# A change to a kernel

A Trainium2 kernel in raw Bass. Each change is traced through the code before it is run; then its result is given, and at the end why.

## The inputs

From the reference program:

~~~python
D_MODEL = 1024
BATCH = 1
SEQ = 256
DEPTH = 2
HGRN_HEADS = 4
HGRN_DIM = 128
HGRN_WIDTH = HGRN_HEADS * HGRN_DIM
RET_HEADS = 4
RET_DIM = 128
RET_WIDTH = RET_HEADS * RET_DIM
SWA_Q_HEADS = 8
SWA_KV_HEADS = 2
SWA_DIM = 64
SWA_Q_WIDTH = SWA_Q_HEADS * SWA_DIM
SWA_KV_WIDTH = SWA_KV_HEADS * SWA_DIM
WINDOW = 128
SWA_BLOCK = 128
N_BRANCHES = 3
CHUNK = 64
ROPE_THETA = 10000.0
N_MEM = 256
X_HEADS = 4
X_DIM = D_MODEL // X_HEADS
PEER_HEADS = 8
PEER_N_KEYS = 128
PEER_N_EXPERTS = PEER_N_KEYS * PEER_N_KEYS
PEER_TOPK = 16
PEER_QDIM = 256
PEER_HALF = PEER_QDIM // 2
PEER_TOK_BLOCK = 128
EPS = 1e-6
NEG_BIG = -1e30
TINY = 1e-30
IN_SIZES = (HGRN_WIDTH,) * 4 + (RET_WIDTH,) * 4 + (SWA_Q_WIDTH, SWA_KV_WIDTH, SWA_KV_WIDTH, N_BRANCHES * D_MODEL)
IN_COLS = int(sum(IN_SIZES))
IN_SPLITS = tuple(int(c) for c in np.cumsum(IN_SIZES)[:-1])
kernel_name = 'hybrid_hgrn2_retnet_swa_peer'
_drawn_inputs = setup_inputs
def setup_inputs(seed: int = 0) -> dict:
    key = jax.random.key(seed)
    ks = jax.random.split(key, 24)
    f32 = jnp.float32
    nrm = lambda k, shape, scale: jax.random.normal(k, shape, f32) * scale
    gain = lambda k, shape: 1.0 + 0.02 * jax.random.normal(k, shape, f32)
    offset = jax.random.randint(ks[2], (BATCH, 1), 0, 4096, dtype=jnp.int32)
    positions = offset + jnp.arange(SEQ, dtype=jnp.int32)[None, :]
    return {
        'x': nrm(ks[0], (BATCH, SEQ, D_MODEL), 1.0),
        'mem': nrm(ks[1], (BATCH, N_MEM, D_MODEL), 1.0),
        'positions': positions,
        'ln_mix': gain(ks[3], (DEPTH, D_MODEL)),
        'w_in': nrm(ks[4], (DEPTH, D_MODEL, IN_COLS), D_MODEL ** -0.5),
        'lb_param': nrm(ks[5], (DEPTH, HGRN_WIDTH), 1.0),
        'hgrn_norm': gain(ks[6], (DEPTH, HGRN_WIDTH)),
        'swa_sinks': nrm(ks[7], (DEPTH, SWA_Q_HEADS), 0.5),
        'w_br_hgrn': nrm(ks[8], (DEPTH, HGRN_WIDTH, D_MODEL), HGRN_WIDTH ** -0.5),
        'w_br_ret': nrm(ks[9], (DEPTH, RET_WIDTH, D_MODEL), RET_WIDTH ** -0.5),
        'w_br_swa': nrm(ks[10], (DEPTH, SWA_Q_WIDTH, D_MODEL), SWA_Q_WIDTH ** -0.5),
        'w_out': nrm(ks[11], (DEPTH, D_MODEL, D_MODEL), D_MODEL ** -0.5),
        'ln_xq': gain(ks[12], (DEPTH, D_MODEL)),
        'ln_xkv': gain(ks[13], (DEPTH, D_MODEL)),
        'w_xq': nrm(ks[14], (DEPTH, D_MODEL, D_MODEL), D_MODEL ** -0.5),
        'w_xk': nrm(ks[15], (DEPTH, D_MODEL, D_MODEL), D_MODEL ** -0.5),
        'w_xv': nrm(ks[16], (DEPTH, D_MODEL, D_MODEL), D_MODEL ** -0.5),
        'w_xo': nrm(ks[17], (DEPTH, D_MODEL, D_MODEL), D_MODEL ** -0.5),
        'ln_ffn': gain(ks[18], (DEPTH, D_MODEL)),
        'peer_wq': nrm(ks[19], (DEPTH, D_MODEL, PEER_HEADS * PEER_QDIM), D_MODEL ** -0.5),
        'peer_keys': nrm(ks[20], (DEPTH, 2, PEER_HEADS, PEER_N_KEYS, PEER_HALF), PEER_HALF ** -0.5),
        'peer_u': nrm(ks[21], (DEPTH, PEER_N_EXPERTS, D_MODEL), D_MODEL ** -0.5),
        'peer_v': nrm(ks[22], (DEPTH, PEER_N_EXPERTS, D_MODEL), PEER_HEADS ** -0.5),
        'ln_final': gain(ks[23], (D_MODEL,)),
    }
def setup_inputs(seed=0):
    import zlib
    import numpy as np
    out = dict(_drawn_inputs(seed))
    spreads = {}
    factors = {'swa_sinks': 4.165, 'ln_xq': 3.651, 'ln_xkv': 3.042, 'ln_final': 2.904}
    for name, (base, spread) in spreads.items():
        noise = np.random.default_rng([zlib.crc32(name.encode()), seed]).standard_normal(out[name].shape)
        drawn = base * np.exp(spread * noise) if base else spread * noise
        out[name] = jnp.asarray(drawn.astype(out[name].dtype))
    for name, factor in factors.items():
        out[name] = (out[name] * factor).astype(out[name].dtype)
    return out
~~~

## The kernel

This version passes the check below. Parts that the changes do not touch are left out, as marked.

~~~python
from contextlib import ExitStack
import numpy as np
import concourse.bass as bass
from concourse import mybir
ALU = mybir.AluOpType
ACT = mybir.ActivationFunctionType
AX = mybir.AxisListType
F32 = mybir.dt.float32
F32R = mybir.dt.float32r
BF16 = mybir.dt.bfloat16
I32 = mybir.dt.int32
U32 = mybir.dt.uint32
P = 128
D = 1024
KC = D // P
T = 256
NT = T // P
DEPTH = 2
# ... lines 19 to 21 left out
HEADS = 4
SWA_DIM = 64
# ... lines 24 to 27 left out
NK = 128
SLOTS = 4
AHEAD = 96
BATCH = 4
# ... lines 32 to 42 left out
G_RQ, G_RK, G_RV, G_RG, G_SQ, G_SKV, G_HF, G_HQ, G_HI, G_HG = range(10)
# ... lines 44 to 53 left out
GROUPS = G_TAIL + N_TAIL
T_RQ, T_RV, T_RG, T_SQ, T_SKV, T_HF, T_HQ, T_HI, T_HG, T_GATE = 0, 8, 10, 14, 18, 20, 24, 28, 30, 34
# ... lines 56 to 59 left out
SQUARES = KC + KC + KC // 2
GATES_OF = (0, KC, 2 * KC)
HALF, QUARTER = 64, 32
RET_HALF = P // 2
LEVELS = (0, 1, 2, 4, 8, 16, 32, 64, 128)
def lay_constants():
# ... lines 66 to 71 left out
    def rotation(dim):
        r = np.zeros((P, P), f)
        for p in range(P):
            half = (p % dim) < dim // 2
# ... lines 76 to 101 left out
def build(nc, a):
    ctx = ExitStack()
    with ctx:
# ... lines 105 to 107 left out
        def sem(name):
            if name not in sems:
                sems[name] = ctx.enter_context(nc.semaphore(name))
            return sems[name]
        x = sb("x", [P, KC, T])
        ring = sb("ring", [P, SLOTS, D])
        w_hi = sb("w_hi", [P, SLOTS, D], F32R)
        w_lo = sb("w_lo", [P, SLOTS, D], F32R)
        h_r = sb("h_r", [P, 2, KC, T], F32R)
        with nc.sbuf_tensor("o_r", [P, 6144], F32R) as o_r:
# ... lines 118 to 120 left out
        ident = sb("ident", [P, P])
        iota = sb("iota", [P, P], BF16)
        iota_f = sb("iota_f", [P, P])
        ones = sb("ones", [P, P])
# ... lines 125 to 131 left out
        low = sb("low", [P, HEADS])
        oml = sb("oml", [P, HEADS])
        eps_pair = sb("eps", [P, 2])
        eps, spare = eps_pair[:, 0:1], eps_pair[:, 1:2]
        rinv = sb("rinv", [P, T])
# ... lines 137 to 144 left out
        def part(at, *shape, dt=F32, of=arena):
            n = int(np.prod(shape)) // (2 if dt is BF16 else 1)
            v = of[:, at:at + n]
            if of is arena and dt is not F32:
                v = v.bitcast(dt)
            if len(shape) == 1:
                return v
            names = "abcd"[:len(shape)]
            return v.rearrange(f"p ({' '.join(names)}) -> p {' '.join(names)}",
                               **{k: n for k, n in zip(names, shape)})
# ... lines 155 to 194 left out
        square = part(14592, KC, T)
# ... lines 196 to 224 left out
        y_rows = part(0, NT, D)
# ... lines 226 to 233 left out
        u_r = [part(0, KC, T, of=o_r), part(2048, KC, T, of=o_r)]
        v_r = [part(6144, KC, T, of=arena_r), part(8192, KC, T, of=arena_r)]
        hr = [h_r[:, 0], h_r[:, 1]]
        gated_r = [part(0, 2, T, of=o_r), part(512, 2, T, of=o_r)]
        bank = ctx.enter_context(nc.psum_tensor("banks", [P, 8, 512], F32))
# ... lines 239 to 259 left out
        def tile_out(n):
            return bank[:, 4 + n % 2, 0:T]
# ... lines 262 to 265 left out
            return bank[:, 2 + i % 2, 0:4 * n].rearrange("p (j b m) -> p j b m", j=HEADS * NT, m=LEVELS[i])
        def level_rows(i):
            n = max(2 * LEVELS[i], QUARTER)
# ... lines 269 to 274 stand in the diff
            return pview(6 - 4 * parity, 2, "p (t u b) -> p t u b", t=BATCH, u=2)
        def batches_of(q):
            n = BATCHES // MIXED
# ... lines 278 to 282 left out
        def loaded(eng, g, s):
            eng.wait_ge(sem(f"slot{s}_loaded"), (g + 1) * 16)
        def used(eng, g, s):
            eng.wait_ge(sem(f"slot{s}_used"), g + 2)
        block = ctx.enter_context(nc.Block())
        @block.sync
        def _(sp):
            sp.dma_start(lbp, a["lb"]).then_inc(sem("lb_loaded"), 16)
            sp.dma_start(smalls[:, :, :], a["small"]).then_inc(sem("small_loaded"), 16)
            def load(g, s):
                sp.dma_start(ring[:, s, :], a["stream"][bass.ds(g * SLOTS + s, 1)].rearrange("a p n -> (a p) n")
                             ).then_inc(sem(f"slot{s}_loaded"), 16)
# ... lines 295 to 298 left out
            for dst, src in ((freq[:, :], a["c_freq"]), (ident[:, :], a["c_ident"]), (iota_f[:, :], a["c_iota"])):
                sp.dma_start(dst, src).then_inc(sem("consts"), 16)
            load(0, 2)
            load(0, 3)
            def refill(g, s):
                sp.wait_ge(sem(f"low{s}"), g)
                load(g, s)
            for l in range(DEPTH):
                def gate_tile(j, parity):
                    sp.wait_ge(sem("multiplied"), l * NK + j * GB - GB)
                    sp.dma_start(gate_tiles[:, parity], a["gates"][:, :, bass.ds(j * GB, GB), :].rearrange("c p b t -> p c b t")
                                 ).then_inc(sem(f"gate{parity}_loaded"), 16)
# ... lines 311 to 315 left out
                for parity in range(2):
                    sp.wait_ge(sem(f"gates_kept{parity}"), l * 128 + 144)
# ... lines 318 to 348 left out
            for t, half, made, at in ((0, 0, "final", 1), (0, 1, "final", 2), (1, 0, "final_act", 1), (1, 1, "final", 3)):
                sp.wait_ge(sem(made), at)
# ... lines 351 to 354 left out
        N_CONST = 3 * 16
        @block.gpsimd
        def _(pool):
            def low_part(g, s):
                pool.wait_ge(sem(f"high{s}"), g + 1)
# ... lines 360 to 365 stand in the diff
                            low_part(l * GROUPS + g, s)
        @block.tensor
        def _(pe):
# ... lines 369 to 372 left out
            for s in range(SLOTS):
                pe.sem_inc(sem(f"slot{s}_used"), 1)
            def rms_sums(src, chunks, ready, at, out):
                pe.wait_ge(ready, at)
# ... lines 377 to 393 stand in the diff
                pe.matmul(bank[:, 6, 0:T], ones[:, :], square[:, 0, :], start=True, stop=True).then_inc(sem("summed"), 1)
            for l in range(DEPTH):
                def ev(name, n=1, per=1):
                    pe.wait_ge(sem(name), l * per + n)
                def settle():
                    pe.sem_inc(sem("pe_settled"), 1)
                def wait_tile(g, s):
                    pe.wait_ge(sem(f"low{s}"), l * GROUPS + g + 1)
                def bank_free(n):
                    pe.wait_ge(sem("bank_free"), l * TILES + n + 1)
                def all_free(n):
                    pe.wait_ge(sem("bank_free"), l * TILES + n + 2)
                def product3(out, lhs, rhs, first, last):
                    pe.matmul(out, lhs[0], rhs[0], start=first, stop=False)
                    pe.matmul(out, lhs[0], rhs[1], start=False, stop=False)
# ... lines 409 to 415 stand in the diff
                        if norm is not None:
                            ev("p_ready", norm * SLOTS + k // 2 + 1, 3 * SLOTS)
                        if parts:
# ... lines 419 to 425 stand in the diff
                        if pairs and k % 2 == 0:
                            ev(pairs, k // 2 + 1, KC // 2)
                        hi, lo = weights(s, k)
                        pe.matmul(wide_out(s), hi, src[:, :, k, :], start=(k == 0), stop=False)
                        m = pe.matmul(tile_out(s), lo, src[:, 0, k, :], start=False, stop=(k == KC - 1))
                    return m
                def wide_tile(g, s, n, src, pairs=None):
                    wait_tile(g, s)
                    bank_free(n)
                    wide_chunks(s, src, range(KC), pairs).then_inc(sem(f"slot{s}_used"), 1)
                def token_group(g, n, src):
                    for s in range(SLOTS):
                        wait_tile(g, s)
                        for t in range(NT):
# ... lines 440 to 445 left out
                            if t:
                                m.then_inc(sem(f"slot{s}_used"), 1)
                            elif s == SLOTS - 1:
                                m.then_inc(sem("token_half"), 1)
                def group(g, n, tile, src):
                    for s in range(SLOTS):
                        tile(g, s, n + s, src)
                def groups(g0, count, n0, tile, src):
# ... lines 454 to 465 stand in the diff
                group(G_RG, T_RG, feature_tile, hr)
                ev("ret_roped")
                for pair in range(HEADS // 2):
# ... lines 469 to 479 left out
                for s in range(2, SLOTS):
                    wait_tile(G_SKV, s)
                    pe.sem_inc(sem(f"slot{s}_used"), 1)
# ... lines 483 to 486 left out
                def weighted(values, scores, out0):
                    for hd in range(HEADS):
                        o = pview(out0, 2, "p (h t) -> p h t", h=HEADS)[:, hd, :]
                        v = values[:, :, hd * P:(hd + 1) * P]
                        first, across, second = scores(hd)
# ... lines 492 to 542 left out
                if l == 0:
                    rms_sums(square, KC, sem("mem_squared"), 1, bank[:, 6, 0:T]).then_inc(sem("mem_summed"), 1)
# ... lines 545 to 601 left out
                def branch_group(b):
# ... lines 603 to 605 left out
                    for s in range(SLOTS):
# ... lines 607 to 612 left out
                        m.then_inc(sem(f"slot{s}_used"), 1)
# ... lines 614 to 623 left out
                for s, chunks in ((0, range(KC - 2)), (1, range(KC - 2)), (0, range(KC - 2, KC)), (1, range(KC - 2, KC))):
# ... lines 625 to 628 left out
                    if KC - 1 in chunks:
                        m.then_inc(sem(f"slot{s}_used"), 1)
# ... lines 631 to 672 left out
                def key_scores(i, r):
                    pe.wait_ge(sem("bank_free"), l * TILES + T_WQ + (i * 2 + r + 1) * SLOTS + 2)
# ... lines 675 to 684 left out
                for i in range(2):
                    for r in range(2):
                        for k in range(SLOTS):
                            first = (i, r) == (0, 0)
                            feature_tile(G_WQ + i * 2 + r, k, T_WQ + (i * 2 + r) * SLOTS + k, v_r if first else hr,
                                         norm=2 if (i, r, k) == (0, 1, 0) else None, parts="v_ready" if first and k == 0 else None)
# ... lines 691 to 697 left out
                def up(g, s, b, parity):
                    wait_tile(g, s)
                    pe.wait_ge(sem("up_free"), l * NK + b + 1)
                    for k in range(KC):
                        m = product3(tile_out(parity), weights(s, k), [v[:, k, :] for v in hr], k == 0, k == KC - 1)
                    m.then_inc(sem(f"slot{s}_used"), 1)
                def up_wide(g, s, b, parity):
                    wait_tile(g, s)
                    pe.wait_ge(sem("up_free"), l * NK + b + 1)
# ... lines 707 to 710 left out
                    m.then_inc(sem(f"slot{s}_used"), 1)
# ... lines 712 to 743 left out
                ev("spread_free", BATCHES + 2, BATCHES)
                if l + 1 == DEPTH:
                    for t in range(NT):
# ... lines 747 to 760 stand in the diff
                    pe.wait_ge(sem("gated"), l * NK + n + 1)
                    down_part(s, parity, 0, first).then_inc(sem("down_half"), 1)
                    down_part(s, parity, 1, first).then_inc(sem(f"slot{s}_used"), 1)
                def main(i, first):
                    for r in range(2):
                        up_wide(G_MAIN + i, 2 * r, AHEAD + i * 2 + r, r)
                        down(G_MAIN + i, 2 * r + 1, i * 2 + r, r, first and r == 0)
                settle()
                main(0, l + 1 < DEPTH)
                with pe.Fori(1, N_MAIN) as i:
                    main(i, False)
                settle()
                with pe.Fori(0, N_TAIL - 1) as i:
                    for s in range(SLOTS):
# ... lines 775 to 797 stand in the diff
                loaded(act, g, s)
                act.activation(w_hi[:, s, :], ring[:, s, :], ACT.Copy).then_inc(sem(f"high{s}"), 1)
            act.sem_inc(sem("bank_free"), 2)
# ... lines 801 to 804 left out
            for parity in range(2):
                act.sem_inc(sem(f"gates_kept{parity}"), 16)
# ... lines 807 to 809 left out
            def squares(b):
                act.activation(square[:, 2 * b:2 * b + 2, :], x[:, 2 * b:2 * b + 2, :], ACT.Square
                               ).then_inc(sem("squared"), 1)
            def unscaled_high(b, gain):
                for k in (2 * b, 2 * b + 1):
                    act.activation(u_r[0][:, k, :], x[:, k, :], ACT.Copy, scale=gain[:, k:k + 1]).then_inc(sem("u_high"), 1)
            high_part(0, 0)
            act.wait_ge(sem("small_loaded"), 16)
# ... lines 818 to 827 stand in the diff
                act.activation(rinv[:, :], bank[:, b, 0:T], ACT.Sqrt, bias=eps[:, :], scale=1.0 / D
                               ).then_inc(sem("rooted"), 1)
            for l in range(DEPTH):
                def ev(name, n=1, per=1):
                    act.wait_ge(sem(name), l * per + n)
                def copied(n):
                    act.wait_ge(sem("bank_free"), l * TILES + n + 2)
                def split_next(g, s):
                    used(act, l * GROUPS + g, s)
                    high_part(l * GROUPS + g + 1, s)
                def parts(src, dst, made, at, per, done):
                    ev(made, at, per)
                    act.activation(dst, src, ACT.Copy).then_inc(sem(done), 1)
                def pair_high(n, b):
                    parts(pair_of(b), hr[0][:, 2 * b:2 * b + 2, :], "p_made", n * SLOTS + b + 1, 3 * SLOTS, "p_high")
# ... lines 843 to 848 stand in the diff
                    if t < SLOTS:
                        pair_high(0, t)
                    if t == SLOTS:
                        for dst, src in ((decay, a["c_decay"]), (level_mask, a["c_level"]), (window, a["c_window"])):
                            act.dma_start(dst, src).then_inc(sem("tables"), 16)
                        act.dma_start(mem, a["mem"]).then_inc(sem("mem_loaded"), 16)
                def evac(g, s, dst):
                    used(act, l * GROUPS + g, s)
                    act.activation(dst, tile_out(s).rearrange("p (a t) -> p a t", a=dst.shape[1]), ACT.Copy
                                   ).then_inc(sem("bank_free"), 1)
                    high_part(l * GROUPS + g + 1, s)
                def evac_low(g, s, dst):
                    used(act, l * GROUPS + g, s)
                    act.activation(dst, wide_out(s)[:, 1:2, :], ACT.Copy).then_inc(sem("low_out"), 1)
# ... lines 863 to 874 left out
                def token_half(t, g, n, dst):
# ... lines 876 to 879 left out
                    act.activation(dst(t), bank[:, 4 + t, :], ACT.Copy).then_inc(sem("bank_free"), 1)
# ... lines 881 to 929 left out
                if l == 0:
                    act.wait_ge(sem("mem_loaded"), 16)
                    act.activation(square, mem, ACT.Square).then_inc(sem("mem_squared"), 1)
# ... lines 933 to 1012 left out
                def square_of(k, n):
                    act.wait_ge(sem("bank_free"), l * TILES + n + k + 3)
                    act.activation(square[:, k, :] if k else fold, x[:, k, :], ACT.Square).then_inc(sem("squared"), 1)
# ... lines 1016 to 1060 left out
                for i in range(2):
                    for s in range(SLOTS):
                        split_next(G_XO + i, s)
                        k = i * SLOTS + s
                        act.wait_ge(sem("bank_free"), l * TILES + T_XO + k + 3)
# ... lines 1066 to 1088 left out
                def gelu(g, s, parity, slot):
                    used(act, l * GROUPS + g, s)
                    act.activation(actv[:, slot, :] if isinstance(slot, int) else
                                   actv[:, bass.ds(slot, 1), :].rearrange("p a t -> p (a t)"),
                                   tile_out(parity), ACT.Gelu).then_inc(sem("up_free"), 1)
# ... lines 1094 to 1134 left out
                def gated_high(m, parity):
                    act.wait_ge(sem("multiplied"), l * NK + m + 1)
# ... lines 1137 to 1142 left out
                def gelu_whole(n, r):
                    act.wait_ge(sem("up_whole"), l * (NK - AHEAD) + n + 1)
                    act.activation(actv[:, TURN + n, :] if isinstance(n, int) else
                                   actv[:, bass.ds(TURN + n, 1), :].rearrange("p a t -> p (a t)"),
                                   tile_out(r), ACT.Gelu).then_inc(sem("up_free"), 1)
# ... lines 1148 to 1159 left out
                def tail(i, last):
                    for s in range(SLOTS):
                        if not (last and s == SLOTS - 1):
                            gated_high(NK - AHEAD + i * SLOTS + s + 1, (s + 1) % 2)
                        if not last:
                            split_next(G_TAIL + i, s)
                with act.Fori(0, N_TAIL - 1) as i:
                    tail(i, False)
                tail(N_TAIL - 1, True)
# ... lines 1169 to 1175 stand in the diff
                if l + 1 == DEPTH:
                    ev("down_half", NK, NK)
                    act.activation(square[:, 0:4, :].rearrange("p k t -> p (k t)"), row_sum(0), ACT.Square,
                                   accum_out=rsum[:, 0:1]).then_inc(sem("row_squared"), 1)
# ... lines 1180 to 1186 stand in the diff
                    act.activation(rsum[:, 3:4], rsum[:, 1:2], ACT.Identity, bias=eps[:, :], scale=1.0 / D
                                   ).then_inc(sem("row_squared"), 1)
                    for s in range(SLOTS):
                        used(act, l * GROUPS + GROUPS - 1, s)
                    act.activation(square[:, 6:8, :].rearrange("p k t -> p (k t)"), bank[:, 3, :], ACT.Square,
                                   accum_out=rsum[:, 2:3]).then_inc(sem("row_squared"), 1)
                    act.wait_ge(sem("row_squared"), 4)
                    act.activation(mx[:, 1:2], rsum[:, 2:3], ACT.Sqrt, bias=rsum[:, 3:4], scale=1.0 / D
                                   ).then_inc(sem("row_rooted"), 1)
                    act.wait_ge(sem("row_scale"), 1)
                    act.wait_ge(sem("row_gained"), 1)
# ... lines 1198 to 1207 stand in the diff
                for b in range(KC // 2):
                    ev("x_added", b + 1, 4)
                    if l + 1 < DEPTH:
                        unscaled_high(b, small)
                    if b:
                        squares(b - 1)
                squares(KC // 2 - 1)
        @block.vector
        def _(dve):
# ... lines 1217 to 1223 left out
            dve.memset(ones[:, :], 1.0).then_inc(sem("setup_dve"), 1)
# ... lines 1225 to 1244 left out
            def low_whole(g, s):
                dve.wait_ge(sem(f"high{s}"), g + 1)
                dve.tensor_tensor(w_lo[:, s, :], ring[:, s, :], w_hi[:, s, :], ALU.subtract).then_inc(sem(f"low{s}"), 1)
            def unscaled_low(k, gain, at):
                dve.wait_ge(sem("u_high"), at + k + 1)
                dve.scalar_tensor_tensor(u_r[1][:, k, :], x[:, k, :], gain[:, k:k + 1], u_r[0][:, k, :],
                                         ALU.mult, ALU.subtract).then_inc(sem("u_ready"), 1)
# ... lines 1252 to 1255 left out
                dve.wait_ge(sem(f"x{k // 2 * 2}_loaded"), 16)
                unscaled_low(k, smalls[:, 0, 0:KC], 0)
            low_whole(0, 1)
# ... lines 1259 to 1267 stand in the diff
            def invert(n):
                dve.wait_ge(sem("rooted"), n + 1)
                dve.reciprocal(rinv[:, :], rinv[:, :]).then_inc(sem("inverted"), 1)
                dve.wait_ge(sem("inverted"), n + 1)
            chained = [0]
            for l in range(DEPTH):
# ... lines 1274 to 1277 left out
                def ev(name, n=1, per=1):
                    dve.wait_ge(sem(name), l * per + n)
                def settle():
                    dve.sem_inc(sem("settled"), 1)
                def out_of_banks(n):
                    dve.wait_ge(sem("bank_free"), l * TILES + n + 2)
                def low_of(dst, src, hi, high, at, per, done):
                    ev(high, at, per)
                    dve.tensor_tensor(dst, src, hi, ALU.subtract).then_inc(sem(done), 1)
# ... lines 1287 to 1295 left out
                def angle(n, dst, quarter):
                    link(dve.tensor_scalar(turn, ang, 1 / two_pi, quarter, ALU.mult, ALU.add))
                    link(dve.tensor_scalar(turn, turn, magic, None, ALU.add))
                    link(dve.tensor_scalar(turn, turn, magic, None, ALU.subtract))
                    link(dve.scalar_tensor_tensor(red, turn, -c1, ang, ALU.mult, ALU.add))
                    link(dve.scalar_tensor_tensor(red, turn, -c2, red, ALU.mult, ALU.add))
                    link(dve.scalar_tensor_tensor(red, turn, -c3, red, ALU.mult, ALU.add))
# ... lines 1303 to 1313 stand in the diff
                        ins = dve.scalar_tensor_tensor(pair_of(b)[:, c, :], x[:, k, :], gain[:, k:k + 1], rinv_p,
                                                       ALU.mult, ALU.mult)
                    ins.then_inc(sem("p_made"), 1)
# ... lines 1317 to 1327 stand in the diff
                pair_low(0, 0)
# ... lines 1329 to 1334 stand in the diff
                ev("rope_tables", 32, 32)
                link(dve.tensor_copy(posf, posi))
# ... lines 1337 to 1424 left out
                def halves(v, m):
# ... lines 1426 to 1493 left out
                def gate_branch(b, tiles=range(SLOTS)):
                    g0 = GATES_OF[b]
                    ev("gates_ready", b + 1, 3)
                    for s in tiles:
# ... lines 1498 to 1501 left out
                        if b == 0:
                            dve.tensor_tensor(o, y, g, ALU.mult).then_inc(sem("bank_free"), 1)
                        else:
                            dve.tensor_tensor(g, y, g, ALU.mult).then_inc(sem("bank_free"), 1)
# ... lines 1506 to 1518 left out
                summed = pview(6, 2, "p (h t) -> p h t", h=HEADS)
# ... lines 1520 to 1533 left out
                    dve.wait_ge(sem("squared"), l * SQUARES + KC // 2 + n * KC + k + 1)
# ... lines 1535 to 1543 left out
                    dve.tensor_tensor(o, o, tile_out(k), ALU.add).then_inc(sem("bank_free"), 1)
# ... lines 1545 to 1557 left out
                    dve.tensor_tensor(dst[:, k, :], tile_out(k), dst[:, k, :], ALU.add).then_inc(sem("bank_free"), 1)
# ... lines 1559 to 1676 left out
                def one_hots(i, j, parity):
# ... lines 1678 to 1681 left out
                    for t in range(BATCH):
                        at = bass.ds(i * P + j * BATCH + t, 1)
# ... lines 1684 to 1689 left out
                def spread_out(i, j, parity):
                    dve.wait_ge(sem("table_high"), l * BATCHES + i * (BATCHES // MIXED) + j + 1)
                    table = table_out(parity).rearrange("p t u b -> p u b t")
                    at = j % per_chunk * BATCH
                    chunk = stage[:, j // per_chunk % 2, :, at:at + BATCH]
                    dve.tensor_tensor(chunk, chunk, table[:, 1], ALU.add).then_inc(sem("spread_free"), 1)
                def low_part(g, s):
                    dve.wait_ge(sem(f"high{s}"), l * GROUPS + g + 1)
                    dve.tensor_tensor(w_lo[:, s, :], ring[:, s, :], w_hi[:, s, :], ALU.subtract
                                      ).then_inc(sem(f"low{s}"), 1)
                settle()
                for i in range(MIXED):
                    dve.wait_ge(sem("sel_turned_out"), l * NT + i + 1)
                    at = bass.ds(i * P, P)
# ... lines 1704 to 1706 left out
                    dve.tensor_copy(w_first, w_head_r[:, at]).then_inc(sem("weights_split"), 1)
# ... lines 1708 to 1715 left out
                def multiply(m, slot, parity, b):
                    a3 = actv[:, slot, :] if isinstance(slot, int) else \
                        actv[:, bass.ds(slot, 1), :].rearrange("p a t -> p (a t)")
                    if not (isinstance(m, int) and m == 0):
                        dve.wait_ge(sem("gated"), l * NK + m)
# ... lines 1721 to 1723 left out
                def gated_low(m, parity):
                    dve.wait_ge(sem("gated_high"), l * NK + m + 1)
                    dve.tensor_tensor(gated_r[1][:, parity, :], product, gated_r[0][:, parity, :],
                                      ALU.subtract).then_inc(sem("gated"), 1)
# ... lines 1728 to 1730 left out
                dve.wait_ge(sem("up_free"), l * NK + AHEAD + 2)
# ... lines 1732 to 1734 left out
                def add_up(n, r):
                    dve.wait_ge(sem("up_low"), l * (NK - AHEAD) + n + 1)
                    dve.tensor_tensor(tile_out(r), tile_out(r), low_half[:, r, :], ALU.add).then_inc(sem("up_whole"), 1)
# ... lines 1738 to 1753 left out
                def tail(i, last):
                    for r in range(16):
                        s, g = r % 4, G_TAIL + i * 4 + r // 4
                        n = NK - AHEAD + i * 16 + r
                        if not (last and r == 15):
                            used(dve, l * GROUPS + g - (s == 0), (s - 1) % 4)
                            dve.wait_ge(sem("up_free"), l * NK + n + 4)
# ... lines 1761 to 1771 left out
                if l + 1 == DEPTH:
# ... lines 1773 to 1782 left out
                    dve.tensor_tensor(square[:, 0:2, :].rearrange("p k t -> p (k t)"), bank[:, 2, :], gfin[:, 0:512], ALU.mult
                                      ).then_inc(sem("row_gained"), 1)
                    dve.wait_ge(sem("row_rooted"), 2)
                    dve.reciprocal(mx[:, 1:2], mx[:, 1:2]).then_inc(sem("row_scale"), 1)
                    dve.wait_ge(sem("row_scale"), 1)
# ... lines 1788 to 1802 stand in the diff
                    if b + 1 < KC // 2:
                        add_y(b + 1)
# ... lines 1805 to 1814 stand in the diff
    from concourse.bass_utils import run_bass_kernel_spmd
    f = np.float32
# ... lines 1817 to 1819 left out
    def tiles(w):
# ... lines 1821 to 1826 left out
    pair = np.concatenate([np.r_[j * SWA_DIM:(j + 1) * SWA_DIM, (j + 4) * SWA_DIM:(j + 5) * SWA_DIM] for j in range(4)])
    halves = np.concatenate([np.r_[h * P + s * RET_HALF:h * P + (s + 1) * RET_HALF]
# ... lines 1829 to 1837 left out
        for g, part in ((G_RQ, rq[:, halves]), (G_RK, rk[:, halves]), (G_RG, rg), (G_SQ, sq[:, pair]), (G_HF, hf), (G_HQ, hq),
                        (G_HG, hg), (G_GATE, gl[:, :late]), (G_LATE, gl[:, late:]), (G_XK, w_xk[l]), (G_OUT, w_out[l]),
                        (G_XQ, w_xq[l]), (G_XO, w_xo[l]), (G_WQ, peer_wq[l])):
            put(g, tiles(np.asarray(part)))
        for g, part in ((G_RV, rv), (G_HI, hi), (G_XV, w_xv[l])):
            put(g, token_tiles(np.asarray(part)))
        for s, part in enumerate((sv, sk, sk, sk)):
            put(G_SKV, tiles(part), s)
        for b, part in enumerate((w_br_ret[l], np.asarray(w_br_swa[l])[pair], w_br_hgrn[l])):
# ... lines 1847 to 1879 left out
~~~

## The check

Each version is built for the chip and then run in the instruction-level simulator with its race detector on. The run must end, and the outputs must be finite and agree with the reference within bounds. A version can fail by a data race, a semaphore race, a deadlock, NaN or inf, wrong values, a read of memory that it has not written, or a refusal by the build. The simulator fills memory that was never written with NaN and refuses most reads of bytes that still belong to an earlier tile.

## Change 1, to the kernel above

~~~diff
--- before.py
+++ after.py
@@ -269,6 +269,10 @@
             return [slice(p0, p0 + n) for p0 in range(0, P, n)]
         def row_sum(t):
             return bank[:, 2 * t:2 * t + 2, :].rearrange("p b n -> p (b n)")
+        def early_out(n):
+            return bank[:, (6, 3)[n - 2], 0:T]
+        def turned(b):
+            return bank[:, (6, 7, 0, 1)[b], :]
         def wide_out(n):
             return bank[:, 4 + n % 2, :].rearrange("p (u t) -> p u t", u=2)
         def table_out(parity):
@@ -360,6 +364,8 @@
                 pool.tensor_tensor(w_lo[:, s, :], ring[:, s, :], w_hi[:, s, :], ALU.subtract
                                    ).then_inc(sem(f"low{s}"), 1)
             for l in range(DEPTH):
+                if l:
+                    low_part(l * GROUPS, 2)
                 for g0, g1 in ((1, G_GATE), (G_GATE + 1, G_MAIN)):
                     with pool.Fori(g0, g1) as g:
                         for s in range(SLOTS):
@@ -377,17 +383,10 @@
                 for k in range(chunks):
                     m = pe.matmul(out, ones[:, :], src[:, k, :], start=(k == 0), stop=(k == chunks - 1))
                 return m
-            def rms_pairs(at, b=6):
-                for k in range(KC):
-                    if k % 2 == 0:
-                        pe.wait_ge(sem("squared"), at + k // 2 + 1)
-                    m = pe.matmul(bank[:, b, 0:T], ones[:, :], square[:, k, :], start=(k == 0), stop=(k == KC - 1))
-                m.then_inc(sem("summed"), 1)
             def folded_pairs(l):
-                for b, ready, at in ((0, "folded", 2 * l), (KC // 2 - 1, "squared", l * SQUARES + KC // 2)):
-                    pe.wait_ge(sem(ready), at)
-                    for k in (2 * b, 2 * b + 1):
-                        m = pe.matmul(bank[:, 0, 0:T], ones[:, :], square[:, k, :], start=(k == 0), stop=(k == KC - 1))
+                pe.wait_ge(sem("folded"), (l + 1) * (KC // 2 - 1))
+                for k in range(2):
+                    m = pe.matmul(bank[:, 0, 0:T], ones[:, :], square[:, k, :], start=(k == 0), stop=(k == 1))
                 m.then_inc(sem("summed"), 1)
             def folded_sum(n):
                 pe.wait_ge(sem("tiles_folded"), n + 1)
@@ -409,7 +408,7 @@
                     return pe.matmul(out, lhs[1], rhs[0], start=False, stop=last)
                 def weights(s, k):
                     return [w[:, s, k * P:(k + 1) * P] for w in (w_hi, w_lo)]
-                def feature_tile(g, s, n, src, norm=None, pairs=None, parts=None):
+                def feature_tile(g, s, n, src, norm=None, pairs=None, parts=None, out=None):
                     wait_tile(g, s)
                     bank_free(n)
                     for k in range(KC):
@@ -419,7 +418,8 @@
                             ev(parts, k + 1, KC)
                         if pairs and k % 2 == 0:
                             ev(pairs, k // 2 + 1, KC // 2)
-                        m = product3(tile_out(s), weights(s, k), [v[:, k, :] for v in src], k == 0, k == KC - 1)
+                        m = product3(tile_out(s) if out is None else out, weights(s, k), [v[:, k, :] for v in src],
+                                     k == 0, k == KC - 1)
                     m.then_inc(sem(f"slot{s}_used"), 1)
                 def wide_chunks(s, src, chunks, pairs):
                     for k in chunks:
@@ -454,12 +454,37 @@
                     settle()
                     with pe.Fori(0, count) as i:
                         group(g0 + i, n0 + i * SLOTS, tile, src)
+                def first_tiles(tiles):
+                    for t in tiles:
+                        pe.wait_ge(sem(f"{'low' if l else 'high'}{t}"), l * GROUPS + 1)
+                        bank_free(T_RQ + t)
+                    for b in range(KC // 2):
+                        pair = [(t, k) for t in tiles for k in (2 * b, 2 * b + 1)]
+                        pe.wait_ge(sem("u_high"), l * KC + 2 * b + 2)
+                        for t, k in pair:
+                            pe.matmul(tile_out(t), weights(t, k)[0], u_r[0][:, k, :], start=(k == 0), stop=False)
+                        if b == 0:
+                            for t in tiles:
+                                wait_tile(G_RQ, t)
+                        for t, k in pair:
+                            pe.matmul(tile_out(t), weights(t, k)[1], u_r[0][:, k, :], start=False, stop=False)
+                        pe.wait_ge(sem("u_ready"), l * KC + 2 * b + 2)
+                        for t, k in pair:
+                            m = pe.matmul(tile_out(t), weights(t, k)[0], u_r[1][:, k, :], start=False, stop=(k == KC - 1))
+                            if k == KC - 1:
+                                m.then_inc(sem(f"slot{t}_used"), 1)
                 settle()
-                for t in range(2 * SLOTS):
-                    feature_tile(G_RQ + t // SLOTS, t % SLOTS, T_RQ + t, u_r, parts=None if t else "u_ready")
-                    if t == 0:
-                        folded_pairs(l) if l else rms_pairs(0, 0)
-                        pe.wait_ge(sem("consts"), N_CONST)
+                if l:
+                    first_tiles((0, 1))
+                else:
+                    first_tiles((0,))
+                    feature_tile(G_RQ, 1, T_RQ + 1, u_r)
+                folded_pairs(l)
+                pe.wait_ge(sem("consts"), N_CONST)
+                for s in (2, 3):
+                    feature_tile(G_RQ, s, T_RQ + 1, u_r, out=early_out(s))
+                for s in range(SLOTS):
+                    feature_tile(G_RQ + 1, s, T_RQ + SLOTS + s, u_r)
                 ev("p_ready", SLOTS, 3 * SLOTS)
                 ev("rope_tables", 32, 32)
                 token_group(G_RV, T_RV, hr)
@@ -747,14 +772,12 @@
                         for k in range(KC):
                             pe.matmul(bank[:, 2 * t + k // 4, k % 4 * P:(k % 4 + 1) * P], x[:, k, t * P:(t + 1) * P],
                                       ident[:, :], is_transpose=True, start=(k % 4 == 0), stop=True, skip_group_check=True)
-                def down_part(s, parity, t, first=False, by_half=False):
-                    parts = [(u, v, half) for u, v in ((0, 0), (1, 0), (0, 1)) for half in range(2)]
-                    for u, v, half in sorted(parts, key=lambda p: p[2]) if by_half else parts:
-                        m = pe.matmul(bank[:, 2 * t + half, :], gated_r[v][:, parity, t * P:(t + 1) * P],
-                                      (w_hi, w_lo)[u][:, s, half * 512:(half + 1) * 512],
-                                      start=(first and (u, v) == (0, 0)), stop=True, skip_group_check=True)
-                        if by_half and half == 0 and v:
-                            m.then_inc(sem("first_columns"), 1)
+                def down_part(s, parity, t, first=False, halves=(0, 1)):
+                    for u, v in ((0, 0), (1, 0), (0, 1)):
+                        for half in halves:
+                            m = pe.matmul(bank[:, 2 * t + half, :], gated_r[v][:, parity, t * P:(t + 1) * P],
+                                          (w_hi, w_lo)[u][:, s, half * 512:(half + 1) * 512],
+                                          start=(first and (u, v) == (0, 0)), stop=True, skip_group_check=True)
                     return m
                 def down(g, s, n, parity, first=False):
                     wait_tile(g, s)
@@ -775,23 +798,27 @@
                         down(G_TAIL + i, s, NK - AHEAD + i * SLOTS + s, s % 2)
                 for s in range(2):
                     down(GROUPS - 1, s, NK - SLOTS + s, s % 2)
-                for s in range(2, SLOTS):
-                    wait_tile(GROUPS - 1, s)
-                    ev("gated", NK - SLOTS + s + 1, NK)
-                    down_part(s, s % 2, 0).then_inc(sem("down_half"), 1)
-                for s in range(2, SLOTS):
-                    last = l + 1 == DEPTH and s == SLOTS - 1
-                    down_part(s, s % 2, 1, by_half=last).then_inc(sem(f"slot{s}_used"), 1)
+                wait_tile(GROUPS - 1, 2)
+                ev("gated", NK - 1, NK)
+                down_part(2, 0, 0).then_inc(sem("down_half"), 1)
+                down_part(2, 0, 1, halves=(0,))
+                wait_tile(GROUPS - 1, 3)
+                ev("gated", NK, NK)
+                down_part(3, 1, 0).then_inc(sem("down_half"), 1)
+                down_part(2, 0, 1, halves=(1,)).then_inc(sem("slot2_used"), 1)
+                down_part(3, 1, 1, halves=(0,)).then_inc(sem("first_columns"), 1)
+                down_part(3, 1, 1, halves=(1,)).then_inc(sem("slot3_used"), 1)
                 if l + 1 < DEPTH:
                     pe.wait_ge(sem("up_free"), l * NK + NK + 2)
-                    for t in range(NT):
-                        for k in range(KC):
-                            if k % 4 == 0:
-                                ev(f"y_out{t}{k // 4}")
-                            m = pe.transpose(bank[:, 4 + k // 2, (k % 2) * T + t * P:(k % 2) * T + (t + 1) * P],
-                                             y_rows[:, t, k * P:(k + 1) * P], ident[:, :])
-                            if t and k % 2:
-                                m.then_inc(sem("y_turned"), 1)
+                    for b in range(KC // 2):
+                        for t in range(NT):
+                            if b % 2 == 0:
+                                ev(f"y_out{t}{b // 2}")
+                            for c in range(2):
+                                k = 2 * b + c
+                                m = pe.transpose(turned(b)[:, c * T + t * P:c * T + (t + 1) * P],
+                                                 y_rows[:, t, k * P:(k + 1) * P], ident[:, :])
+                        m.then_inc(sem("y_turned"), 1)
         @block.scalar
         def _(act):
             def high_part(g, s):
@@ -818,10 +845,9 @@
             for b in range(KC // 2):
                 act.wait_ge(sem(f"x{2 * b}_loaded"), 16)
                 unscaled_high(b, smalls[:, 0, 0:KC])
-                if b:
-                    squares(b - 1)
             high_part(0, 1)
-            squares(KC // 2 - 1)
+            for b in range(KC // 2):
+                squares(b)
             high_part(0, 2)
             def take_root(n, b=6):
                 act.wait_ge(sem("summed"), n + 1)
@@ -843,6 +869,8 @@
                 for dst, src in ((posi, a["pos"].partition_broadcast(P).rearrange("p a t -> p (a t)")), (rot, a["c_rot"])):
                     act.dma_start(dst, src).then_inc(sem("rope_tables"), 16)
                 split_next(-1, 3)
+                if l:
+                    act.activation(spare[:, :], eps[:, :], ACT.Sqrt)
                 take_root(l * 3, 0)
                 for t in range(2 * SLOTS):
                     split_next(G_RQ + t // SLOTS, t % SLOTS)
@@ -1169,7 +1197,8 @@
                 if l + 1 < DEPTH:
                     split_next(GROUPS - 1, 0)
                     split_next(GROUPS - 1, 1)
-                act.activation(spare[:, :], eps[:, :], ACT.Sqrt)
+                if l + 1 == DEPTH:
+                    act.activation(spare[:, :], eps[:, :], ACT.Sqrt)
                 def y_out(t, half):
                     act.activation(y_rows[:, t, half * 512:(half + 1) * 512], bank[:, 2 * t + half, :], ACT.Copy
                                    ).then_inc(sem(f"y_out{t}{half}"), 1)
@@ -1180,7 +1209,7 @@
                     act.wait_ge(sem("row_squared"), 1)
                     act.activation(mx[:, 0:1], rsum[:, 0:1], ACT.Sqrt, bias=eps[:, :], scale=1.0 / D
                                    ).then_inc(sem("row_rooted"), 1)
-                    act.wait_ge(sem("first_columns"), 1)
+                    ev("first_columns")
                     act.activation(square[:, 4:6, :].rearrange("p k t -> p (k t)"), bank[:, 2, :], ACT.Square,
                                    accum_out=rsum[:, 1:2]).then_inc(sem("row_squared"), 1)
                     act.wait_ge(sem("row_squared"), 2)
@@ -1198,10 +1227,10 @@
                     act.activation(y_rows[:, 1, 0:512], square[:, 0:2, :].rearrange("p k t -> p (k t)"), ACT.Copy,
                                    scale=mx[:, 1:2]).then_inc(sem("final_act"), 1)
                     continue
-                split_next(GROUPS - 1, 2)
                 ev("down_half", NK, NK)
                 y_out(0, 0)
                 y_out(0, 1)
+                split_next(GROUPS - 1, 2)
                 for s in range(SLOTS):
                     used(act, l * GROUPS + GROUPS - 1, s)
                 y_out(1, 1)
@@ -1259,9 +1288,11 @@
             def fold_pair(l, b):
                 dve.wait_ge(sem("squared"), l * SQUARES + b + 1)
                 if b > 1:
-                    dve.wait_ge(sem("folded"), 2 * l - 1)
+                    dve.wait_ge(sem("folded"), l * (KC // 2 - 1) + b - 1)
                 o = square[:, 0:2, :]
                 dve.tensor_tensor(o, o, square[:, 2 * b:2 * b + 2, :], ALU.add).then_inc(sem("folded"), 1)
+            for b in range(1, KC // 2):
+                fold_pair(0, b)
             low_whole(0, 2)
             dve.wait_ge(sem("consts"), N_CONST)
             link(dve.tensor_copy(iota[:, :], iota_f[:, :]))
@@ -1303,11 +1334,13 @@
                     link(dve.tensor_scalar(red_p, red, quarter * two_pi, pi, ALU.add, ALU.min))
                     dve.tensor_scalar(dst[:, n, :], red_p, -pi, None, ALU.max).then_inc(sem("angles"), 1)
                     ev("angles", 2 * n + (1 if quarter == 0 else 2), 4)
-                def scaled_evac(g, s, dst):
+                def scaled_evac(g, s, dst, src=None):
                     used(dve, l * GROUPS + g, s)
-                    dve.tensor_tensor(dst, tile_out(s), rinv[:, :], ALU.mult).then_inc(sem("bank_free"), 1)
+                    dve.tensor_tensor(dst, tile_out(s) if src is None else src, rinv[:, :], ALU.mult
+                                      ).then_inc(sem("bank_free"), 1)
                 def first_evac(t):
-                    scaled_evac(G_RQ + t // SLOTS, t % SLOTS, part(0, 2 * HEADS, T)[:, t, :])
+                    scaled_evac(G_RQ + t // SLOTS, t % SLOTS, part(0, 2 * HEADS, T)[:, t, :],
+                                early_out(t) if t in (2, 3) else None)
                 def scaled_pair(b, gain):
                     for c in range(2):
                         k = 2 * b + c
@@ -1317,11 +1350,11 @@
                 def pair_low(n, b):
                     low_of(hr[1][:, 2 * b:2 * b + 2, :], pair_of(b), hr[0][:, 2 * b:2 * b + 2, :], "p_high",
                            n * SLOTS + b + 1, 3 * SLOTS, "p_ready")
+                low_whole(l * GROUPS, 3)
                 invert(l * 3)
                 first_evac(0)
                 link(dve.tensor_copy(rinv_p, rinv[:, :]))
                 scaled_pair(0, gain["mix"])
-                low_whole(l * GROUPS, 3)
                 first_evac(1)
                 scaled_pair(1, gain["mix"])
                 first_evac(2)
@@ -1329,6 +1362,7 @@
                 scaled_pair(2, gain["mix"])
                 first_evac(3)
                 pair_low(0, 1)
+                out_of_banks(T_RQ + SLOTS)
                 scaled_pair(3, gain["mix"])
                 first_evac(4)
                 pair_low(0, 2)
@@ -1788,15 +1822,14 @@
                     scaled_row(1, 1)
                     continue
                 link(dve.tensor_copy(small[:, :], smalls[:, l + 1, :]))
-                for s in range(SLOTS - 1):
+                for s in range(2):
                     low_whole(l * GROUPS + GROUPS, s)
-                for s in range(SLOTS):
-                    used(dve, l * GROUPS + GROUPS - 1, s)
+                ev("first_columns")
                 dve.tensor_copy(y_rows[:, 1, 0:512], bank[:, 2, :]).then_inc(sem("y_out10"), 1)
                 def add_y(b):
                     ev("y_turned", b + 1, 4)
                     o = x[:, 2 * b:2 * b + 2, :]
-                    dve.tensor_tensor(o, o, bank[:, 4 + b, :].rearrange("p (c t) -> p c t", c=2), ALU.add
+                    dve.tensor_tensor(o, o, turned(b).rearrange("p (c t) -> p c t", c=2), ALU.add
                                       ).then_inc(sem("x_added"), 1)
                 add_y(0)
                 for b in range(KC // 2):
@@ -1805,10 +1838,9 @@
                     for k in (2 * b, 2 * b + 1):
                         if l + 1 < DEPTH:
                             unscaled_low(k, small, l * KC + KC)
-                    if b == KC // 2 - 2 and l + 1 < DEPTH:
-                        fold_pair(l + 1, 1)
                 if l + 1 < DEPTH:
-                    fold_pair(l + 1, 2)
+                    for b in range(1, KC // 2):
+                        fold_pair(l + 1, b)
 def kernel(x, mem, positions, ln_mix, w_in, lb_param, hgrn_norm, swa_sinks, w_br_hgrn, w_br_ret, w_br_swa, w_out,
            ln_xq, ln_xkv, w_xq, w_xk, w_xv, w_xo, ln_ffn, peer_wq, peer_keys, peer_u, peer_v, ln_final):
     import concourse.bacc as bacc
~~~

### Trace

1. Hunks in order.
- `early_out` gives bank 6 (n=2) or 3 (n=3); `turned` gives banks 6, 7, 0, 1.
- Pool takes `low_part(l*GROUPS, 2)` for l=1.
- `rms_pairs` goes; `folded_pairs` waits `folded`, sums two chunks into bank 0.
- `feature_tile` gains `out`.
- `first_tiles` is new; slots 2 and 3 of G_RQ write `early_out` and wait `bank_free(T_RQ+1)`.
- `down_part` takes `halves`; the tail is reordered; `first_columns` fires every layer.
- Transposes run b-outer into `turned(b)`.
- ACT: setup squares move; the dummy Sqrt moves; `ev("first_columns")`; `split_next(GROUPS-1, 2)` moves.
- DVE: setup folds; `low_whole(.,3)` earlier; `first_evac` source; new `out_of_banks`; end-of-layer waits and folds.

2. `folded`. Three increments per layer. Setup `fold_pair(0,b)`: b=1 waits `squared`≥2; b=2 waits `squared`≥3, `folded`≥1; b=3 waits `squared`≥4, `folded`≥2. Layer 1: `folded`≥4, 5. PE waits 3, then 6. One engine increments, each rewrite of `square[:, 0:2]` waits the previous one, and the counts agree. Bank 0's reader `take_root` waits `summed`, one increment per layer as before.

3. `first_columns`. One increment per layer. `ev` has n=1, per=1: DVE waits 1 at l=0, ACT waits 2 at l=1. DVE takes `continue` in the last layer before its `ev`. Counts close. `down_half` still gets two tail increments, `slot2_used` and `slot3_used` one each.

4. `low2`. DVE's end loop drops s=2; Pool supplies it, waiting `high2`≥GROUPS+1, after its last group G_MAIN-1 of layer 0. `split_next(GROUPS-1, 2)` waits `slot2_used`, which follows the last PE read of slot 2, so rewriting `w_lo[:, 2]` is ordered. Its move behind `y_out(0,*)` forms no cycle, since `slot2_used` comes before any transpose.

5. `bank_free` base. ACT seeds 2; tile n's evacuation makes it n+3. `bank_free(n)` waits n+1, meaning tile n-2 is out. With T_RQ=0, l=0:
- `first_tiles` waits 1 for tile 0 and `feature_tile` waits 2 for tile 1: none of this group.
- Tiles 2, 3 wait 2. They write banks 6 and 3, not 4 and 5.
- Tile 4 (bank 4) waits 5, tile 2 out, hence tile 0 out in DVE order. Tile 5 waits 6, covering tile 1.

6. Deadlock at the new `out_of_banks(T_RQ+SLOTS)`? It waits 4+2=6, reached by `first_evac(3)`, issued earlier on DVE. What `pair_of` aliases is left out; `scaled_pair` needs `rinv_p`, which follows `folded_pairs` and so PE's first tiles. The earlier `low_whole(l*GROUPS,3)` needs `high3` from `split_next(-1,3)`, which ACT issues before `take_root`; it depends on no later DVE work.

7. Banks 6 and 3 as `early_out`. At l=1, bank 6 was read by `add_y(0)`. PE's `first_tiles` waits `u_high`≥10, produced after `ev("x_added", 1, 4)`: closed. Bank 3 was read by `y_out(1,1)`, which the transposes at b=2, t=1 wait for. Of the later writers, `folded_sum` and the `mem_squared` sum into bank 6 come after `token_group`, whose bank waits are left out. `ev("p_ready", SLOTS, …)` needs `pair_low(0,3)`, issued behind DVE's wait on 6; both early evacuations are complete by then.

8. `first_tiles` operands. At l=0 it waits `high0`≥1 for `w_hi`, `u_high` 2, 4, 6, 8 for `u_r[0]`, `wait_tile` before the first `w_lo` use, `u_ready` 2..8 for `u_r[1]`. At l=1 the values are 10..16. Two groups interleave in banks 4 and 5, separate banks; `start` is set once per bank at k=0. Tile 1 at l=0 follows after `u_ready`≥8.

9. DVE's copy of bank 2 now waits `first_columns` only. The last write to bank 2 is `down_part(3,1,1,halves=(0,))`, which carries that increment; the Trainium skill's "PSUM — Partial Sum Buffer" page states matmuls complete in program order. The remaining matmuls write bank 3. The following `add_y` waits `y_turned`. The dropped `used` waits also ordered the write to `y_rows[:, 1, 0:512]` (arena 1024..1535); earlier users of those bytes are in left-out lines.

10. Transposes into `turned(b)`, l=0.
- b=0: bank 6, waits `y_out00`, `y_out10`.
- b=1: bank 7, same data columns 256..511, no new wait needed.
- b=2: bank 0, columns 512..767, waits `y_out01` then `y_out11`. Was bank 0's reader `y_out(0,0)` done? b=0 waited `y_out00`.
- b=3: bank 1; reader `y_out(0,1)`, waited at b=2.
Banks 6 and 7 were transpose targets at this point in the old code too, under the same `up_free` wait, but that alone is no proof: earlier they began after `y_out00`/`y_out01` as well, and their last readers `spread_out` are covered by `ev("spread_free", BATCHES + 2, BATCHES)`.
`y_turned` fires four times, after both t. `add_y(b)` reads bank `turned(b)` while PE writes the next, a different bank.

11. Bank 0 at l=1: `folded_pairs(1)` writes it; `add_y(2)` read it. `first_tiles` waited `u_high`≥16, which follows `x_added`≥4: closed. Banks 4, 5 at l=1: last readers were the gelu and `add_up`, covered by `up_free`≥NK+2 before the transposes.

12. `square` at the layer end. ACT's `squares(b-1)` follows `x_added` b+1. DVE's folds come after all `add_y` and `unscaled_low`, which need `u_high`; ACT issues `unscaled_high(3)` after `x_added`≥4, given by `add_y(3)` at DVE's b=2. No cycle. `fold_pair(1,1)` waits `squared`≥SQUARES+2=22, which covers both pairs; 20 per layer is 4+8+8, with the four end-of-layer squares numbered 21..24.
`fold_pair(0,b)` reads `square` only; setup squares follow all four `x*_loaded` waits on ACT. PE's `ones` wait sits in left-out lines 369 to 372.

13. The dummy Sqrt writes `spare` twice in layer 1: once at the start (`if l`), once at the end (`l+1 == DEPTH`). The old code also wrote it once per layer with no increment. Many ACT waits on results of later ACT instructions lie between the two writes, and ScalarE's queue is strict FIFO; the distance is nearly a whole layer as before. `eps` is only read.

14. `u_r` rewrite: `gated_r` aliases `u_r[0]` in `o_r`. `unscaled_high` waits `x_added`, after `y_turned`, after all down matmuls: closed. `w_hi[:,3]` is rewritten by `split_next(-1,3)` after `slot3_used`.

15. Same-engine neighbour: `low_whole(.,3)` now precedes `invert`, touching disjoint buffers. `invert` rewrites `rinv` under `rooted` as before. At l=1 Pool and DVE each increment `low2`, in different groups, chained through `high2`/`slot2_used`; SP's `refill` waits `low2`≥g, and each increment needs the previous group consumed.

16. Weighing. No count disagrees and no cycle appears in the printed lines. The riskiest new accesses are the transposes into banks 0 and 1, closed by `ev(f"y_out{t}{b // 2}")`, and tile 2 into bank 6, closed by the `u_high` wait. A residual race could lie in left-out lines: bank 3 or 6 users, or `y_rows` aliasing after the dropped `used` waits. The forecast is a pass.

Verdict before the run: it passes the check (chance of passing: 66 in 100).

### Result

The version passed the check. It also gave the right result on a Trainium2 chip.

## Why change 1 passed

A near version failed with a data race:

~~~text
PsumBankConflict: PSUM bank conflict (core 0): DVE READ(banks) and the earlier PE WRITE(banks) both use PSUM bank 4, partitions 0-31, and nothing orders them: the earlier instruction is PE instruction #98 and engine DVE is only synchronized with PE instructions through #74.
Prior Instruction I-1042 :  PE Matmult out=[dt.float32@banks_set+2304:[[4096, 128], [1, 256]]] in=[dt.float32r@o_r_set+1792:[[6144, 128], [1, 256]], dt.float32r@w_lo_set+2944:[[4096, 128], [1, 128]]] start_tensor_calc=False stop_tensor_calc=True tile_size=(128, 128) tile_position=(0, 0)  update:S[slot2_used]++1
[cut]
~~~

From that version to this one:

~~~diff
--- before.py
+++ after.py
@@ -270,6 +270,6 @@
         def row_sum(t):
             return bank[:, 2 * t:2 * t + 2, :].rearrange("p b n -> p (b n)")
-        def second_out(n):
-            return bank[:, 4 + n % 2, T:2 * T]
+        def early_out(n):
+            return bank[:, (6, 3)[n - 2], 0:T]
         def turned(b):
             return bank[:, (6, 7, 0, 1)[b], :]
@@ -483,5 +483,5 @@
                 pe.wait_ge(sem("consts"), N_CONST)
                 for s in (2, 3):
-                    feature_tile(G_RQ, s, T_RQ + 1, u_r, out=second_out(s))
+                    feature_tile(G_RQ, s, T_RQ + 1, u_r, out=early_out(s))
                 for s in range(SLOTS):
                     feature_tile(G_RQ + 1, s, T_RQ + SLOTS + s, u_r)
@@ -1341,5 +1341,5 @@
                 def first_evac(t):
                     scaled_evac(G_RQ + t // SLOTS, t % SLOTS, part(0, 2 * HEADS, T)[:, t, :],
-                                second_out(t) if t in (2, 3) else None)
+                                early_out(t) if t in (2, 3) else None)
                 def scaled_pair(b, gain):
                     for c in range(2):
@@ -1363,4 +1363,5 @@
                 first_evac(3)
                 pair_low(0, 1)
+                out_of_banks(T_RQ + SLOTS)
                 scaled_pair(3, gain["mix"])
                 first_evac(4)
~~~

The exposed place is the pair of early tiles. `feature_tile(G_RQ, s, T_RQ + 1, u_r, out=early_out(s))` waits `bank_free` ≥ 2 in layer 0, which the seed `act.sem_inc(sem("bank_free"), 2)` already meets. Tiles 2 and 3 can therefore run while DVE still evacuates tiles 0 and 1 from banks 4 and 5, each read ordered only by `used` on its own slot and by the `rooted` wait in `invert`, which reaches no later than `folded_pairs`. What keeps it right is `return bank[:, (6, 3)[n - 2], 0:T]`, a separate bank for each early tile.

The near version's `second_out` put tile 2 in `bank[:, 4 + n % 2, T:2 * T]`. The message's PE write has offset 2304 = 4×512 + 256 and increments `slot2_used`, so it is tile 2's last matmul in bank 4. The DVE read is `first_evac(0)`, the printed DVE read of bank 4 issued before any wait on `slot2_used`. It waits `slot0_used` and follows `invert`'s wait on `rooted`, and neither covers tile 2. The gap from #74 to #98 is 24, the 3 × 8 matmuls of tile 2. The other added line, `out_of_banks(T_RQ + SLOTS)`, stands after `first_evac(3)` and does not order this pair.

The rule comes from the Trainium skill's "PSUM — Partial Sum Buffer" page, and the message agrees: two engines on one bank and quadrant must be ordered even at disjoint columns, or the chip raises a collision error and reads can return wrong data.

In layer 1, bank 6 is freed by `add_y(0)`, reached through the `u_high` wait, and bank 3 by the `y_out11` wait. The passing version also gave the right result on a chip; no chip run of the near version is shown.

The trace in hindsight. Step 5 decided it: tiles 2 and 3 wait only the seeded 2 but "write banks 6 and 3, not 4 and 5". Step 7 closed those banks for layer 1. Step 13 holds for the printed lines: layer 0's write to `spare` moved from that layer's end to the start of layer 1, so the two writes stay nearly a layer apart. Step 2's "one increment per layer" is true of `folded_pairs` alone: `folded_sum` also increments `summed`, and `take_root(l * 3, 0)` counts three per layer. Steps 6, 7, 9 and 12 rested on left-out lines (`pair_of`, `token_group`'s bank waits, earlier users of `y_rows`, the `ones` wait). Step 10 assumed `spread_out` was the last reader of banks 6 and 7, with lines left out. The pass settles step 16's residual doubts for the checker.

To carry over. When a change lets a matmul group start before an earlier PSUM output has been evacuated, check that its target lies in a different bank, not merely other columns of the same bank. Then find the wait that orders it after that bank's last reader.
